# A change to a kernel

A Trainium2 kernel in raw Bass. Each change is traced through the code before it is run; then its result is given, and at the end why.

## The inputs

From the reference program:

~~~python
D_MODEL = 1024
BATCH = 1
SEQ = 512
DEPTH = 2
N_MIXERS = 2
SB_HEADS = 16
SB_HEAD_DIM = D_MODEL // SB_HEADS
Q_BLOCK = 128
HG_EXPAND = 128
HG_HEADS = D_MODEL // HG_EXPAND
HG_KEY_DIM = HG_EXPAND
HG_VAL_DIM = D_MODEL // HG_HEADS
HG_CHUNK = 64
D_FF = 4 * D_MODEL
N_SB = (DEPTH + N_MIXERS - 1) // N_MIXERS
N_HG = DEPTH // N_MIXERS
EPS = 1e-6
CHUNK = 64
CONV_K = 4
GLA_HEADS = 4
GLA_DK = 64
GLA_DV = 128
GLA_QK = GLA_HEADS * GLA_DK
GLA_WIDTH = GLA_HEADS * GLA_DV
GLA_GATE_RANK = 16
GLA_GATE_TEMP = 16.0
DIFF_HEADS = 4
DIFF_DH = 64
DIFF_DV = 2 * DIFF_DH
DIFF_QK = DIFF_HEADS * 2 * DIFF_DH
DIFF_WIDTH = DIFF_HEADS * DIFF_DV
MIX_WIDTH = GLA_WIDTH + DIFF_WIDTH
GLA_CONV_WIDTH = 2 * GLA_QK + GLA_WIDTH
SPLIT_SIZES = (GLA_QK, GLA_QK, GLA_WIDTH, GLA_GATE_RANK, GLA_WIDTH,
               DIFF_QK, DIFF_QK, DIFF_WIDTH, DIFF_WIDTH)
IN_WIDTH = 2 * GLA_QK + 2 * GLA_WIDTH + GLA_GATE_RANK + 2 * DIFF_QK + 2 * DIFF_WIDTH
_drawn_inputs = setup_inputs
def setup_inputs(seed=0):
    out = dict(first_inputs(seed))
    for name, value in second_inputs(seed + 1).items():
        if name != "x":
            out[name + "_2"] = value
    return out
def setup_inputs(seed=0):
    import zlib
    import numpy as np
    out = dict(_drawn_inputs(seed))
    spreads = {}
    factors = {'norm_gains': 2.988,
     'sb_q_gain': 8.0,
     'sb_k_gain': 8.0,
     'hg_norm_gain': 8.0,
     'b_ada_2': 3.701,
     'norm_g_2': 8.0,
     'w_gk_2': 3.286,
     'b_gk_2': 8.0,
     'gla_norm_g_2': 8.0,
     'qn_g_2': 8.0,
     'kn_g_2': 8.0,
     'lam_q1_2': 8.0,
     'lam_k1_2': 8.0,
     'lam_q2_2': 6.952,
     'lam_k2_2': 8.0,
     'diff_norm_g_2': 8.0}
    for name, (base, spread) in spreads.items():
        noise = np.random.default_rng([zlib.crc32(name.encode()), seed]).standard_normal(out[name].shape)
        drawn = base * np.exp(spread * noise) if base else spread * noise
        out[name] = __import__('jax').numpy.asarray(drawn.astype(out[name].dtype))
    for name, factor in factors.items():
        out[name] = (out[name] * factor).astype(out[name].dtype)
    return out
~~~

## The kernel

This version passes the check below. Parts that the changes do not touch are left out, as marked.

~~~python
import math
from contextlib import ExitStack
import numpy as np
import concourse.bass as bass
from concourse import mybir
P = 128
SEQ = 512
D_MODEL = 1024
KT = D_MODEL // P
ST = SEQ // P
D_FF = 4 * D_MODEL
FH = D_FF // 2 // P
# ... lines 13 to 15 left out
DH = 64
PAIRS = D_MODEL // P
HG_HEADS = D_MODEL // P
CHUNK = 64
NCH = SEQ // CHUNK
DIFF_HEADS = 4
GLA_PAIRS = 2
# ... lines 23 to 32 left out
T_ATT_O = T_ATT + 3 * PAIRS
# ... lines 34 to 37 left out
T_B2 = T_MLP1 + 2 * (FH + 2 * KT)
B2_TILES = 1 + 6 * GLA_PAIRS + 4 * DIFF_HEADS + KT
T_END = T_B2 + 2 * B2_TILES
RAW = 4
# ... lines 42 to 50 left out
M_ONES, M_HEADS, M_ID, M_NEGTRI, M_NEGONE, M_MASK = range(6)
R_ID, R_NEGTRI, R_NEGONE, R_MASK = range(4)
# ... lines 53 to 57 left out
    for name, width in [("ng00", KT), ("ng01", KT), ("ng10", KT), ("ng11", KT), ("qg", 1), ("kg", 1), ("hgg", 1),
                        ("c", KT)]:
# ... lines 60 to 62 left out
        for name, width in [("norm_g", KT), ("b_ada", MOD_TILES), ("conv", 4 * KT), ("b_gk", 2), ("gla_g", 1),
                            ("qn", 1), ("kn", 1), ("diff_g", 1), ("lam", 4)]:
# ... lines 65 to 68 left out
class At:
    def __init__(self, rep, j=None, body=0):
        if isinstance(j, int):
            rep, j = rep + j * body, None
        self.rep, self.j, self.body = rep, j, body
    def __add__(self, k):
        return At(self.rep + k, self.j, self.body)
    def of(self, mul, add=0):
        v = self.rep * mul + add
        return v if self.j is None else self.j * (self.body * mul) + v
    @property
    def v(self):
        return self.of(1)
    def map(self, mul, add=0):
        return At(self.rep * mul + add, self.j, self.body * mul)
def build_program(nc, stream, ada_w, x_in, vecs_in, mats_in, lvmask_in, wgk_in, y_out, upto="all"):
    with ExitStack() as ctx:
# ... lines 86 to 116 left out
        ps_g = [psum(f"ps_g{i}", [P, SEQ]) for i in range(2)]
        ps_z = [psum(f"ps_z{i}", [P, SEQ]) for i in range(3)]
# ... lines 119 to 126 left out
        tile_used = sem("tile_used")
        x_ready = sem("x_ready")
# ... lines 129 to 141 left out
        def ev(name):
            if name not in s:
                s[name] = sem(name)
            return s[name]
        def vec(name, k=0):
            return vecs[:, VC[name] + k:VC[name] + k + 1]
        def raw_slot(t):
            return t.rep % (RAW - 1) if t.rep < T_ATT_O else (t.rep - T_ATT_O) % RAW
        def raw_count(t):
            if t.rep < T_ATT_O:
                ring, before, n = RAW - 1, 0, t.rep
            else:
                ring, n = RAW, t.rep - T_ATT_O
                before = T_ATT_O // (RAW - 1) if raw_slot(t) < RAW - 1 else 0
            v = 16 * (before + n // ring + 1)
            return v if t.j is None else t.j * (16 * (t.body // ring)) + v
        def split_hi(act, t):
            act.wait_ge(raw_in[raw_slot(t)], raw_count(t))
            if t.rep >= 2:
                act.wait_ge(tile_used, t.of(1, -1))
            nc.scalar.activation(w_hi[:, t.rep % 2], raw[:, raw_slot(t)], ACT.Copy).then_inc(whi_ready, 1)
        def split_lo(pool, t):
            pool.wait_ge(whi_ready, t.of(1, 1))
            nc.gpsimd.tensor_tensor(w_lo[:, t.rep % 2], raw[:, raw_slot(t)], w_hi[:, t.rep % 2].bitcast(F32),
                                    ALU.subtract).then_inc(wlo_ready, 1)
        def gemm(pe, t, o, rhs, kts, first, last, waits=None, free=None):
            pe.wait_ge(wlo_ready, t.of(1, 1))
            if free:
                pe.wait_ge(*free)
            bank = ps_g[o % 2]
            for n, (k, kk) in enumerate(kts):
                if waits is not None:
                    waits(pe, k)
                hi, lo = rhs(k)
                for m, (w, r) in enumerate([(w_hi, hi), (w_hi, lo), (w_lo, hi)]):
                    ins = nc.tensor.matmul(bank[:], w[:, t.rep % 2, kk], r, start=(first and n == 0 and m == 0),
                                           stop=(last and n == len(kts) - 1 and m == 2))
            if kts[-1][1] == KT - 1:
                ins.then_inc(tile_used, 1)
        def h_rhs(k):
            return h_hi[:, k], h_lo[:, k]
        def a_rhs(k):
            return a_hi(k), a_lo(k)
        ALL = [(k, k) for k in range(KT)]
# ... lines 186 to 195 left out
        def norm_act(act, n, shift=None):
            act.wait_ge(nstat_ready, n + 1)
            act.activation(rstd_x, ps_s[:], ACT.Ln, bias=small[:, 0:1], scale=1.0 / D_MODEL).then_inc(nln_done, 1)
            act.wait_ge(nln_done, n + 1)
            act.activation(rstd_x, rstd_x, ACT.Exp, scale=-0.5).then_inc(nrstd_ready, 1)
            for k in range(KT):
                act.wait_ge(h_tmp, KT * n + k + 1)
                if shift is None:
                    act.activation(h_hi[:, k], tmp_x[k % 2], ACT.Copy).then_inc(hhi_ready, 1)
                else:
                    act.activation(h_hi[:, k], tmp_x[k % 2], ACT.Identity, bias=shift(k)).then_inc(hhi_ready, 1)
        def norm_dve(dve, n, gain, shift=None, tiles_before=0):
            dve.wait_ge(nrstd_ready, n + 1)
            nc.vector.memset(acc[:], 0.0).then_inc(acc_zero, 1)
            if tiles_before:
                dve.wait_ge(tile_used, tiles_before)
            for k in range(KT):
# ... lines 213 to 216 left out
                nc.vector.scalar_tensor_tensor(tmp_x[k % 2], x[:, k], gain(k), rstd_x, ALU.mult,
                                               ALU.mult).then_inc(h_tmp, 1)
# ... lines 219 to 221 left out
        def lo_part(dve, n, k, shift):
            dve.wait_ge(hhi_ready, KT * n + k + 1)
            hi = h_hi[:, k].bitcast(F32)
            if shift is None:
                nc.vector.tensor_tensor(h_lo[:, k], tmp_x[k % 2], hi, ALU.subtract).then_inc(h_ready, 1)
            else:
                nc.vector.scalar_tensor_tensor(h_lo[:, k], tmp_x[k % 2], shift(k), hi, ALU.add,
                                               ALU.subtract).then_inc(h_ready, 1)
# ... lines 230 to 238 stand in the diff
                nc.vector.scalar_tensor_tensor(xd, bank, gate(d), xd, ALU.mult, ALU.add).then_inc(x_ready, 1)
            if squares:
                sum_dve(dve, q)
        def sum_dve(dve, q):
            dve.wait_ge(xsq_ready, q.of(1, 1))
            dve.wait_ge(acc_ready, q.v)
            nc.vector.tensor_tensor(acc[:], acc[:], xsq[q.rep % 2], ALU.add).then_inc(acc_ready, 1)
        def square_act(act, d, r, q):
            act.wait_ge(x_ready, r.of(1, 1))
# ... lines 248 to 250 left out
        def prologue_act(act):
            c3 = small[:, 16:24]
            act.activation(c3, c3, ACT.Exp, scale=-1.0).then_inc(csil_act, 1)
            act.wait_ge(csil_act, 1)
            act.activation(c3, c3, ACT.Ln, bias=1.0).then_inc(csil_act, 1)
# ... lines 256 to 259 left out
        class Unit:
# ... lines 261 to 264 left out
            def act_square(self, act, n, src):
                if n.rep:
                    act.wait_ge(self.stat_ready, n.v)
                act.activation(self.sq, src, ACT.Square).then_inc(self.sq_ready, 1)
# ... lines 269 to 274 left out
            def act_rstd(self, act, n, used, k):
# ... lines 276 to 278 left out
                act.activation(self.rstd, ps_s[:], ACT.Ln, bias=small[:, 0:1],
                               scale=1.0 / self.width).then_inc(self.ln_done, 1)
                act.wait_ge(self.ln_done, n.of(1, 1))
                act.activation(self.rstd, self.rstd, ACT.Exp, scale=-0.5).then_inc(self.rstd_ready, 1)
        class Turn:
# ... lines 284 to 286 left out
            def pe(self, pe, n, src):
# ... lines 288 to 290 left out
                for i in range(ST):
                    ins = nc.tensor.transpose(ps_t[:, i * P:(i + 1) * P], src[:, i * P:(i + 1) * P],
# ... lines 293 to 297 left out
        class LogSig:
# ... lines 299 to 306 left out
            def act(self, act, n):
                act.wait_ge(self.abs_ready, n.of(1, 1))
                act.activation(self.buf, self.buf, ACT.Exp, scale=-1.0).then_inc(self.exp_done, 1)
                act.wait_ge(self.exp_done, n.of(1, 1))
                act.activation(self.buf, self.buf, ACT.Ln, bias=1.0).then_inc(self.ln_ready, 1)
            def dve_min(self, dve, n, src, dst):
                dve.wait_ge(self.ln_ready, n.of(1, 1))
                return nc.vector.scalar_tensor_tensor(dst, src, 0.0, self.buf, ALU.min,
                                                      ALU.subtract).then_inc(self.ready, 1)
# ... lines 316 to 332 left out
        def att_z(pe, a, h):
# ... lines 334 to 338 left out
            for i in (0, 1, 3, 2):
# ... lines 340 to 343 left out
                ins = nc.tensor.matmul(ps_z[c][:, col:col + P], mats_r[:, R_ID], mats_r[:, R_MASK], start=False,
# ... lines 345 to 347 left out
        def att_tri(pe, a, h):
            H = a.map(2, h)
            def add(i, j, last=False):
                (ci, coli), (cj, colj) = Z_AT[i], Z_AT[j]
                w, col = SEQ - P * j, coli + P * (j - i)
                for n, part in enumerate((sp_hi, sp_lo)):
                    ins = nc.tensor.matmul(ps_z[ci][:, col:col + w], mats_r[:, R_NEGTRI if i == j else R_NEGONE],
# ... lines 355 to 367 left out
        def att_pv(pe, a, h):
# ... lines 369 to 373 left out
            for i in range(ST):
                c, col = Z_AT[i]
                w = SEQ - P * i
                ins = nc.tensor.matmul(ps_o[:, P * i:SEQ], vtok[a.rep % 2][:, P * i:P * i + P],
# ... lines 378 to 500 left out
        def pipelined3(eng, step, n):
# ... lines 502 to 506 left out
            step(eng, At(n - 1), At(n - 2), At(n - 3))
            step(eng, None, At(n - 1), At(n - 2))
            step(eng, None, None, At(n - 1))
        def out_steps(eng, step, T, R, Q):
            for d in range(KT):
# ... lines 512 to 520 stand in the diff
        def out_act(act, T, R, Q, squares=True, last=False, begun=False):
            def step(t, d, r, q):
                if not (begun and d.rep == 0):
                    split_hi(act, t + 1)
                if squares:
# ... lines 526 to 532 stand in the diff
            def step(t, d, r, q):
                if not (begun and d.rep == 0):
# ... lines 535 to 541 stand in the diff
            out_steps(dve, lambda t, d, r, q: resid_dve(dve, t, d, r, q, gate, squares), T, R, Q)
        r_b = [scr[:, 8], scr[:, 9]]
        s_b = [scr[:, 10], scr[:, 11]]
        relu_done, asq_ready, ahi_ready, a_ready = ev("relu_done"), ev("asq_ready"), ev("ahi_ready"), ev("a_ready")
# ... lines 546 to 554 left out
        def before(u):
# ... lines 556 to 568 left out
        def modulation_dve(dve, i):
            slot = i.rep % ADA
            dve.wait_ge(ada_in[slot], (i.rep // ADA + 1) * 16 if i.j is None else i.j * 16 + (i.rep // ADA * 16 + 16))
            nc.vector.tensor_tensor(ada_b[slot], ada_b[slot], csil.unsqueeze(2).to_broadcast([P, KT, P]),
                                    ALU.mult).then_inc(ada_mul, 1)
# ... lines 574 to 639 left out
        def ffn_dve(dve, m, T, n, R, Q):
            for half in range(2):
                for quarter in (2 * half, 2 * half + 1):
                    hi, lo = (a_hi0, a_lo0) if quarter % 2 == 0 else (a_hi1, a_lo1)
                    for j in quarter_loop(dve, m, quarter):
                        for k in range(4):
# ... lines 646 to 650 left out
                            dve.wait_ge(a_ready, before(u))
                            nc.vector.tensor_tensor(s_b[k % 2], r_b[k % 2], r_b[k % 2],
                                                    ALU.mult).then_inc(asq_ready, 1)
                            dve.wait_ge(asq_ready, u.of(1, 1))
                            dve.wait_ge(ahi_ready, u.of(1, 1))
                            nc.vector.tensor_tensor(lo[:, at], s_b[k % 2], hi[:, at].bitcast(F32),
                                                    ALU.subtract).then_inc(a_ready, 1)
# ... lines 658 to 664 stand in the diff
            dve.wait_ge(mod_ready, 2 * m + 1)
            g = vecs[:, VC[f"norm_g{m}"]:VC[f"norm_g{m}"] + KT]
            nc.vector.scalar_tensor_tensor(mod[:, m, KT:2 * KT], mod[:, m, KT:2 * KT], 1.0, g, ALU.add,
                                           ALU.mult).then_inc(mod_ready, 1)
# ... lines 669 to 685 left out
        def hg_level_pe(pe, a, n):
# ... lines 687 to 700 left out
            for i in range(ST):
                ts = slice(P * i, P * i + P)
                ins = nc.tensor.matmul(ps_z[n % 3][:, ts], k[:, ts], q[:, ts], start=True, stop=True)
            ins.then_inc(hlev_ready, 1)
        def hg_inter_pe(pe, a):
            def part(bank, col, k, j):
# ... lines 707 to 717 left out
        def hg_pv_pe(pe, a):
# ... lines 719 to 722 left out
            for i in range(ST):
                for j in range(i, ST):
                    s = sd_b[:, P * i:P * i + P] if i == j else si_b[:, P * INTER[i, j]:P * INTER[i, j] + P]
                    ins = nc.tensor.matmul(ps_o[:, P * j:P * j + P], hv[a.rep % 2][:, P * i:P * i + P], s,
# ... lines 727 to 770 left out
        def hg_front_act(act, g, part):
# ... lines 772 to 784 left out
            else:
                n = g.map(3, part - 1)
                dst, done = (qq[par], hqe_ready) if part == 2 else (sg[par], hsg_ready)
# ... lines 788 to 822 left out
        def hg_front_dve(dve, g, part, stage=0):
# ... lines 824 to 830 left out
            bank = ps_g[(part) % 2][:]
# ... lines 832 to 943 left out
        def hg_pool(pool, g, a, b):
# ... lines 945 to 949 left out
            elif a: split_lo(pool, At(T_HG_O + 1))
            for i, l in enumerate([(2, 3), (4, 5), (6, 7)]):
                if a:
                    for k in l:
                        hg_d_pool(pool, a, k)
# ... lines 955 to 996 stand in the diff
        def swish_n(c, it, l):
            return l * len(SWISH) + SWISH.index((c, it)) + 1
        def item_n(it, l, per=1):
            return (l * (GLA_PAIRS if it[0] == "gla" else DIFF_HEADS) + it[1]) * per
        def parity(it):
            return ITEMS.index(it) % 2
        res = [[scr[:, 6 * i + k] for k in range(6)] for i in range(2)]
        cv_b, bls_b, gx_b, glr_b = [scr[:, 12], scr[:, 13]], scr[:, 14], scr[:, 15], scr[:, 16]
        gb_b = [scr2[:, 0], scr2[:, 1]]
        bsq_b, brstd_b, bot_b, bvT_b = (scr2[:, 2 + i] for i in range(4))
        dec_b, ktok_b, vtok_b = scr2[:, 6], scr2[:, 7], [scr2[:, 8], scr2[:, 9]]
        st_b = scr2[:, 10:12].rearrange("p a s -> p (a s)")
        at_b = scr2[:, 6:10]
# ... lines 1010 to 1015 stand in the diff
        gdec_ready, gdec_exp, gdec_end, gk_ready = ev("gdec_ready"), ev("gdec_exp"), ev("gdec_end"), ev("gk_ready")
        gu_ready, gs_ready, go_ready = ev("gu_ready"), ev("gs_ready"), ev("go_ready")
        ds_ready, dmask_ready, dmax_ready, dneg_ready, dexp_ready = (ev("ds_ready"), ev("dmask_ready"),
                                                                     ev("dmax_ready"), ev("dneg_ready"), ev("dexp_ready"))
# ... lines 1020 to 1022 left out
        bog_ready, bohi_ready, bolo_ready = ev("bog_ready"), ev("bohi_ready"), ev("bolo_ready")
        N_BACK = 2 * GLA_PAIRS + DIFF_HEADS
        def out_n(it, m, l):
            return l * N_BACK + (2 * it[1] + m if it[0] == "gla" else 2 * GLA_PAIRS + it[1])
        def reader(tile, l):
            if tile == 0:
                return glr_ready, l + 1
# ... lines 1030 to 1036 stand in the diff
                return bstd_used, nth(STATS, ("qk"[c], ("diff", h)), l).v + 1
            if c == 2:
                return dv_ready, item_n(("diff", h), l) + 1
            return bres_ready, swish_n(c, ("diff", h), l)
        def stat_src(name, it, l):
            t = T_B2 + l * B2_TILES + FIRST_TILE[it]
# ... lines 1043 to 1048 stand in the diff
                it = s[-1]
                if s[0] == "gemm":
                    tile, half = s[1], s[2]
                    gemm(pe, At(T + tile), T + tile, h_rhs, H2 if half else H1, not half, bool(half),
                         h_waits(4 + l) if tile == 0 else None,
                         reader(tile - 2, l) if tile >= 2 and not half else None)
                elif s[0] == "gate":
                    p = s[1]
# ... lines 1057 to 1062 stand in the diff
                    if n.v:
                        pe.wait_ge(b_unit.ln_done, n.v)
                    nc.tensor.matmul(ps_s[:], mats[:, stat_src(s[1], it, l)[1]], bsq_b, start=True,
                                     stop=True).then_inc(b_unit.stat_ready, 1)
                elif s[0] == "turn":
                    src = {"k": res[parity(it)][1], 0: res[parity(it)][2], 1: res[parity(it)][3], "v": bvT_b}[s[1]]
# ... lines 1069 to 1071 left out
                    elif s[1] in (0, 1):
                        pe.wait_ge(bres_ready, swish_n(2 + s[1], it, l))
                    else:
                        pe.wait_ge(dv_ready, item_n(it, l) + 1)
                    if n.v:
                        pe.wait_ge(b_turn.done, n.v)
                    for i in range(ST):
                        ts = slice(P * i, P * i + P)
# ... lines 1080 to 1086 stand in the diff
                            ins = nc.tensor.matmul(
                                ps_z[c % 2][DH * m:DH * m + DH, P * (c // 2):P * (c // 2) + P],
                                ktok_b[r, P * (c // 2) + DH * m:P * (c // 2) + DH * m + DH],
                                vtok_b[m][r, P * (c // 2):P * (c // 2) + P], start=True, stop=True,
                                skip_group_check=True)
                    ins.then_inc(gu_ready, 1)
                elif s[0] == "read":
                    n = item_n(it, l)
                    pe.wait_ge(gs_ready, (n + 1) * NCH)
                    pe.wait_ge(bog_ready, out_n(it, 0, l))
                    pe.wait_ge(bres_ready, swish_n(0, it, l))
                    for m in range(2):
                        r = slice(DH * m, DH * m + DH)
                        for c in range(NCH):
                            cs = slice(CHUNK * c, CHUNK * c + CHUNK)
                            ins = nc.tensor.matmul((ps_o if m == 0 else ps_z[2])[:, cs], st_b[r, P * c:P * c + P],
                                                   res[parity(it)][0][r, cs], start=True, stop=True)
                        ins.then_inc(go_ready, 1)
                elif s[0] == "scores":
                    j, w = s[1], P * (s[1] + 1)
                    pe.wait_ge(bstd_used, nth(STATS, ("k", it), l).v + 1)
                    pe.wait_ge(dexp_ready, (item_n(it, l) * ST + j) * 2)
                    for m in range(2):
                        r = slice(DH * m, DH * m + DH)
                        nc.tensor.matmul(ps_z[m][:, 0:w], res[parity(it)][0][r, P * j:P * j + P],
                                         res[parity(it)][1][r, 0:w], start=True, stop=True).then_inc(ds_ready, 1)
                elif s[0] == "attn":
# ... lines 1114 to 1116 left out
                    for i in range(j + 1):
                        ts = slice(P * i, P * i + P)
                        ins = nc.tensor.transpose(ps_z[2][:, ts], p_b[j % 2][0][:, ts], mats[:, M_ID])
                    ins.then_inc(dturned, 1)
                elif s[0] == "pv":
                    pe.wait_ge(dat_ready, (item_n(it, l) + 1) * ST)
                    pe.wait_ge(bog_ready, out_n(it, 0, l))
                    for i in range(ST):
                        ins = nc.tensor.matmul(ps_o[:, P * i:SEQ], res[parity(it)][2][:, P * i:P * i + P],
                                               at_b[:, i, P * i:SEQ], start=(i == 0), stop=(i == ST - 1))
                    ins.then_inc(dpv_ready, 1)
        def b2_act(act, l):
            T = T_B2 + l * B2_TILES
            for s in STEPS:
                it = s[-1]
                if s[0] == "gemm" and s[2] == 0:
                    split_hi(act, At(T + s[1] + 1))
# ... lines 1134 to 1145 stand in the diff
                    tile = FIRST_TILE[it] + s[1]
                    act.wait_ge(tile_used, T + tile + 1)
                    bank = ps_g[(T + tile) % 2][:]
                    if s[1] < 2:
                        b_unit.act_square(act, nth(STATS, ("qk"[s[1]], it), l), bank)
                    else:
                        n = nth(TURNS, ("v", it), l)
# ... lines 1153 to 1159 stand in the diff
                        act.wait_ge(go_ready, item_n(it, l, 2) + s[1] + 1)
                        b_unit.act_square(act, n, src[:])
# ... lines 1162 to 1168 stand in the diff
                        act.wait_ge(bog_ready, k + 1)
                        act.activation(a_hi0[:, k % N_BACK], bot_b, ACT.Copy).then_inc(bohi_ready, 1)
                elif s[0] == "decay":
                    act.wait_ge(gdec_ready, item_n(it, l) + 1)
                    act.activation(dec_b, dec_b, ACT.Exp, scale=-1.0 / 16).then_inc(gdec_exp, 1)
                    act.wait_ge(gs_ready, item_n(it, l) * NCH)
                    act.activation(sml[:, 0:NCH], gb_b[it[1]][:, CHUNK - 1:SEQ:CHUNK], ACT.Exp,
                                   scale=1.0 / 16).then_inc(gdec_end, 1)
# ... lines 1177 to 1187 left out
        def b2_silu_dve(dve, l, c, it, src):
            dve.wait_ge(bexp_ready, swish_n(c, it, l))
            dst = res[parity(it)][c]
            scale = float(DH) ** -0.5 if it[0] == "gla" and c == 0 else 1.0
# ... lines 1192 to 1207 stand in the diff
                        cs = slice(CHUNK * c, CHUNK * c + CHUNK)
                        nc.vector.tensor_tensor_scan(gb_b[p][:, cs], mats[:, M_ONES, 0:CHUNK], gx_b[:, cs], 0.0,
                                                     ALU.mult, ALU.add).then_inc(gb_ready, 1)
                elif s[0] == "evac" and (it[0] == "gla" or s[1] == 3):
                    tile, c = FIRST_TILE[it] + s[1], s[1]
# ... lines 1213 to 1245 stand in the diff
                    dve.wait_ge(b_unit.rstd_ready, n + 1)
                    if s[1] in ("q", "k"):
                        gain = vec(f"qn{l}") if s[1] == "q" else small[:, 3 + l:4 + l]
                        nc.vector.scalar_tensor_tensor(res[parity(it)]["qk".index(s[1])], src[:], gain, brstd_b,
                                                       ALU.mult, ALU.mult).then_inc(bstd_used, 1)
                        continue
                    m = s[1] if it[0] == "gla" else 0
                    k = out_n(it, m, l)
                    gain = vec(f"gla_g{l}") if it[0] == "gla" else small[:, 5 + l:6 + l]
                    dve.wait_ge(bolo_ready, k)
                    nc.vector.scalar_tensor_tensor(bot_b, src[:], gain, brstd_b, ALU.mult,
                                                   ALU.mult).then_inc(bstd_used, 1)
# ... lines 1258 to 1270 stand in the diff
                    nc.vector.tensor_tensor(k, k, dec_b, ALU.mult).then_inc(gk_ready, 1)
                elif s[0] == "update":
                    n = item_n(it, l)
# ... lines 1274 to 1276 left out
                    for c in range(NCH):
# ... lines 1278 to 1280 left out
                        else:
                            dve.wait_ge(gs_ready, n * NCH + c)
                            nc.vector.scalar_tensor_tensor(st_b[:, P * c:P * c + P], st_b[:, P * (c - 1):P * c],
                                                           sml[:, c:c + 1], u, ALU.mult, ALU.add).then_inc(gs_ready, 1)
                elif s[0] == "scores":
                    j, w = s[1], P * (s[1] + 1)
                    for m in range(2):
# ... lines 1288 to 1290 left out
                        nc.vector.memset(ps_z[m][0:CHUNK, w - CHUNK:w], NEG).then_inc(dmask_ready, 1)
                        dve.wait_ge(dmask_ready, n + 1)
                        nc.vector.reduce_max(sml[:, 16 + k:17 + k], ps_z[m][:, 0:w], AX.X).then_inc(dmax_ready, 1)
                        dve.wait_ge(dmax_ready, n + 1)
                        nc.vector.tensor_scalar(sml[:, 24 + k:25 + k], sml[:, 16 + k:17 + k], -1.0, None,
                                                ALU.mult).then_inc(dneg_ready, 1)
# ... lines 1297 to 1301 left out
                    nc.vector.tensor_scalar(sml[:, 41 + 2 * j:42 + 2 * j], sml[:, 41 + 2 * j:42 + 2 * j],
                                            sml[:, 48 + l:49 + l], None, ALU.mult).then_inc(dscale_ready, 1)
                    p0, p1 = p_b[j % 2][0][:, 0:w], p_b[j % 2][1][:, 0:w]
                    nc.vector.tensor_scalar(p0, p0, sml[:, 40 + 2 * j:41 + 2 * j], None, ALU.mult).then_inc(dp_ready, 1)
                    dve.wait_ge(dp_ready, n + 1)
                    dve.wait_ge(dscale_ready, n + 1)
                    nc.vector.scalar_tensor_tensor(p0, p1, sml[:, 41 + 2 * j:42 + 2 * j], p0, ALU.mult,
                                                   ALU.add).then_inc(dattn_ready, 1)
                elif s[0] == "attn":
# ... lines 1311 to 1313 left out
                    nc.vector.tensor_copy(at_b[:, 0:j + 1, P * j:P * j + P],
                                          ps_z[2][:, 0:P * (j + 1)].rearrange("p (i q) -> p i q", q=P)
                                          ).then_inc(dat_ready, 1)
        def b2_pool(pool, l):
            T = T_B2 + l * B2_TILES
# ... lines 1319 to 1324 stand in the diff
                    pool.wait_ge(gk_ready, item_n(it, l))
                    g = blocks(gb_b[it[1]], CHUNK)
                    nc.gpsimd.tensor_tensor(blocks(dec_b, CHUNK), g,
                                            g[:, :, CHUNK - 1:CHUNK].to_broadcast([P, NCH, CHUNK]),
# ... lines 1329 to 1335 left out
        def _(sp):
# ... lines 1337 to 1356 left out
            for k in range(KT):
                sp.wait_ge(x_ready, R_LAST[upto] - KT + k + 1)
# ... lines 1359 to 1361 left out
        def _(pe):
# ... lines 1363 to 1367 left out
            out_pe(pe, T_ATT_O, 0, KT, lambda e, k: e.wait_ge(olo_ready, 2 * PAIRS) if k == KT - 1 else None)
# ... lines 1369 to 1371 left out
            if on("hg"):
                norm_pe(pe, 2)
                pipelined3(pe, hg_pe, HG_HEADS)
                out_begun_pe(pe, T_HG_O, 3 * KT, lambda e, k: e.wait_ge(holo_ready, k + 1), OUT_C)
            if on("mlp1"):
                norm_pe(pe, 3)
                ffn_pe(pe, 1, T_MLP1, 3, 4 * KT, 4 * KT)
# ... lines 1379 to 1386 stand in the diff
            act.wait_ge(matr_ready, 6)
            prologue_act(act)
            for k in range(KT):
# ... lines 1390 to 1400 left out
            if on("hg"):
                norm_act(act, 2)
                pipelined3(act, hg_act, HG_HEADS)
                out_act(act, T_HG_O, 3 * KT, 3 * KT, begun=True)
            if on("mlp1"):
                norm_act(act, 3)
                ffn_act(act, 1, T_MLP1, 3, 4 * KT, 4 * KT)
# ... lines 1408 to 1414 stand in the diff
            nc.vector.memset(small[:, 0:1], EPS).then_inc(matr_ready, 1)
            dve.wait_ge(const_in, 64)
            nc.vector.tensor_copy(mats_r[:], mats[:, M_ID:M_ID + 4]).then_inc(matr_ready, 1)
            nc.vector.tensor_scalar(small[:, 1:2], vec("kg"), float(DH) ** -0.5, None, ALU.mult).then_inc(matr_ready, 1)
            c = vecs[:, VC["c"]:VC["c"] + KT]
            absolute(small[:, 16:24], c).then_inc(matr_ready, 1)
            for l in range(2):
# ... lines 1422 to 1425 left out
                nc.vector.tensor_tensor(sml[:, 52 + 2 * l:54 + 2 * l], q, k, ALU.mult).then_inc(matr_ready, 1)
# ... lines 1427 to 1434 left out
            nc.vector.tensor_tensor(csil, c, small[:, 16:24], ALU.mult).then_inc(csil_dve, 1)
            dve.wait_ge(csil_act, 4)
            for l in range(2):
                nc.vector.tensor_scalar(sml[:, 60:61], sml[:, 56 + 2 * l:57 + 2 * l], LAM_INIT[l], None,
                                        ALU.add).then_inc(lam_ready, 1)
# ... lines 1440 to 1464 left out
        def _(pool):
# ... lines 1466 to 1470 left out
            if on("hg"):
                pipelined3(pool, hg_pool, HG_HEADS)
                out_pool(pool, T_HG_O, 3 * KT, 3 * KT, begun=True)
            if on("mlp1"):
# ... lines 1475 to 1481 stand in the diff
        return np.stack(picked)
    def ffn(w1, w2):
        out = []
        for half in range(2):
            out.append(tiles(w1, [half * FH * P + P * i for i in range(FH)]))
            rows = w2[half * FH * P:(half + 1) * FH * P]
            up, down = tiles(rows[:D_MODEL], [P * d for d in range(KT)]), tiles(rows[D_MODEL:], [P * d for d in range(KT)])
# ... lines 1489 to 1538 left out
~~~

## The check

Each version is built for the chip and then run in the instruction-level simulator with its race detector on. The run must end, and the outputs must be finite and agree with the reference within bounds. A version can fail by a data race, a semaphore race, a deadlock, NaN or inf, wrong values, a read of memory that it has not written, or a refusal by the build. The simulator fills memory that was never written with NaN and refuses most reads of bytes that still belong to an earlier tile.

## Change 1, to the kernel above

~~~diff
--- before.py
+++ after.py
@@ -230,9 +230,9 @@
         def h_waits(n):
             return lambda pe, k: pe.wait_ge(h_ready, KT * n + k + 1)
         xsq = [scr[:, 12], scr[:, 13]]
-        def resid_dve(dve, t, d, r, q, gate=None, squares=True):
+        def resid_dve(dve, t, d, r, q, gate=None, squares=True, down=False):
             dve.wait_ge(tile_used, t.of(1, 1))
-            xd, bank = x[:, d.v], ps_g[d.rep % 2][:]
+            xd, bank = x[:, d.v], ps_g[(d if down else t).rep % 2][:]
             if gate is None:
                 nc.vector.tensor_tensor(xd, bank, xd, ALU.add).then_inc(x_ready, 1)
             else:
@@ -512,9 +512,9 @@
                 step(At(T + d), At(d), At(R + d), At(Q + d))
         def out_begun_pe(pe, T, R, ready, kts):
             for d in range(2):
-                gemm(pe, At(T + d), d, a_rhs, kts, False, True, ready)
+                gemm(pe, At(T + d), T + d, a_rhs, kts, False, True, ready)
             for d in range(2, KT):
-                gemm(pe, At(T + d), d, a_rhs, ALL, True, True, None, (x_ready, R + d - 1))
+                gemm(pe, At(T + d), T + d, a_rhs, ALL, True, True, None, (x_ready, R + d - 1))
         def out_pe(pe, T, R, Q, waits):
             out_steps(pe, lambda t, d, r, q: gemm(pe, t, d.rep, a_rhs, ALL, True, True, waits,
                                                   (x_ready, r.of(1, -1)) if r.rep else None), T, R, Q)
@@ -526,7 +526,7 @@
                     square_act(act, d, r, q)
             if last:
                 for d in range(KT - 1):
-                    step(At(T + d), None, None, None)
+                    step(At(T + d), At(d), None, None)
             else:
                 out_steps(act, step, T, R, Q)
         def out_pool(pool, T, R, Q, last=False, begun=False):
@@ -535,7 +535,7 @@
                     split_lo(pool, t + 1)
             if last:
                 for d in range(KT - 1):
-                    step(At(T + d), None, None, None)
+                    step(At(T + d), At(d), None, None)
             else:
                 out_steps(pool, step, T, R, Q)
         def out_dve(dve, T, R, Q, gate=None, squares=True):
@@ -658,7 +658,7 @@
                 with dve.Fori(0, KT // 2) as j:
                     for k in range(2):
                         t, d, r, q = ffn_down_tile(T, R, Q, half, j, k)
-                        resid_dve(dve, t + 1, d, r, q, None, half == 1)
+                        resid_dve(dve, t + 1, d, r, q, None, half == 1, True)
             dve.wait_ge(ada_used, MOD_TILES * (m + 1))
             nc.vector.tensor_tensor(mod[:, m], ps_t[:, 0:MOD_TILES], vecs[:, VC[f"b_ada{m}"]:VC[f"b_ada{m}"] + MOD_TILES],
                                     ALU.add).then_inc(mod_ready, 1)
@@ -955,42 +955,57 @@
                 if g: split_lo(pool, t + (i + 2))
         ITEMS = [("gla", p) for p in range(GLA_PAIRS)] + [("diff", h) for h in range(DIFF_HEADS)]
         FIRST_TILE = {it: 1 + 6 * it[1] if it[0] == "gla" else 1 + 6 * GLA_PAIRS + 4 * it[1] for it in ITEMS}
-        GLA_BACK = [[("decay",)], [("turn", "k")], [("turn", 0)], [("turn", 1)], [("update",)], [("read",)],
-                    [("stat", 0)], [("stat", 1)]]
-        DIFF_BACK = [[("scores", 0)], [("scores", 1)], [("attn", 0), ("scores", 2)], [("attn", 1), ("scores", 3)],
-                     [("attn", 2)], [("attn", 3)], [("pv",)], [("stat", "o")]]
+        OWN = {"gla": {}, "diff": {1: [("evac", 0)], 2: [("stat", "q")], 3: [("evac", 1)], 4: [("stat", "k")],
+                                   5: [("evac", 2)], 6: [("turn", "v")], 7: [("evac", 3)], 8: [("evac2", 3)],
+                                   9: [("evac3", 3)]}}
+        for _c in range(6):
+            for _i, _name in enumerate(("evac", "evac2", "evac3")):
+                OWN["gla"].setdefault(2 * _c + 1 + _i, []).insert(0, (_name, _c))
+        BACK = {("gla", "gla"): {0: [("decay",)], 1: [("decay2",)], 2: [("turn", 0)], 4: [("turn", 1)],
+                                 6: [("turn", "k")], 8: [("update",)], 10: [("read",), ("square", 0)],
+                                 11: [("stat", 0), ("square", 1)], 12: [("olo", 0)], 13: [("stat", 1)],
+                                 14: [("olo", 1)]},
+                ("gla", "diff"): {0: [("decay",)], 1: [("decay2",), ("turn", 0)], 2: [("turn", 1)],
+                                  3: [("turn", "k")], 4: [("update",)], 6: [("read",), ("square", 0)],
+                                  7: [("stat", 0), ("square", 1)], 8: [("olo", 0)], 9: [("stat", 1)],
+                                  10: [("olo", 1)]},
+                ("diff", "diff"): {0: [("scores", 0)], 1: [("scores", 1)], 2: [("attn", 0), ("scores", 2)],
+                                   4: [("attn", 1), ("scores", 3)], 5: [("attn", 2)], 7: [("attn", 3)],
+                                   8: [("pv",), ("square", "o")], 9: [("stat", "o")], 10: [("olo", "o")]}}
+        DRAIN = [[(0, 0, 3)], [(1, 0, 3)], [(0, 3, 5), (1, 3, 4)], [], [(1, 4, 6)], [(0, 5, 7)], [], [(1, 6, 7)]]
         def schedule():
             steps = [("gemm", 0, 0), ("gemm", 0, 1), ("gate_in",)]
+            left = {}
             before = None
             for it in ITEMS + [None]:
-                back = [] if before is None else (GLA_BACK if before[0] == "gla" else DIFF_BACK)
+                n = 0 if it is None else (12 if it[0] == "gla" else 8)
+                due = [list(left.get(i, [])) for i in range(16)]
+                if before:
+                    back = BACK[before[0], it[0] if it else "diff"]
+                    for i in back:
+                        due[i] += [s + (before,) for s in back[i]]
+                if it:
+                    for i in OWN[it[0]]:
+                        due[i] += [s + (it,) for s in OWN[it[0]][i]]
+                    if it[0] == "gla":
+                        due[2].append(("gate", it[1]))
+                        due[3].insert(0, ("gate2", it[1]))
+                for half in range(n):
+                    steps.append(("gemm", FIRST_TILE[it] + half // 2, half % 2))
+                    steps += due[half]
+                left = {i - n: due[i] for i in range(n, 16) if due[i]}
                 if it is None:
-                    steps += [s + (before,) for part in back for s in part]
-                    break
-                n = 6 if it[0] == "gla" else 4
-                late = []
-                for half in range(2 * n):
-                    tile = half // 2
-                    steps.append(("gemm", FIRST_TILE[it] + tile, half % 2))
-                    if half % 2 == 0:
-                        steps += late
-                        late = []
-                    else:
-                        steps.append(("evac", tile, it))
-                        if it[0] == "diff":
-                            late = {0: [("stat", "q", it)], 1: [("stat", "k", it)], 2: [("turn", "v", it)],
-                                    3: []}[tile]
-                    if half == 1 and before is None:
-                        steps += [("gate", 0), ("gate", 1)]
-                    for i, part in enumerate(back):
-                        if (i + 1) * 2 * n // 8 - 1 == half:
-                            steps += [s + (before,) for s in part]
+                    steps.append(("split",))
+                    for i in range(16):
+                        if i < len(DRAIN):
+                            steps += [("out",) + d for d in DRAIN[i]]
+                        steps += due[i]
                 before = it
             return steps
         STEPS = schedule()
         STATS = [s[1:] for s in STEPS if s[0] == "stat"]
         TURNS = [s[1:] for s in STEPS if s[0] == "turn"]
-        SWISH = [s[1:] for s in STEPS if s[0] == "evac" and (s[2][0] == "gla" or s[1] == 3)]
+        SWISH = [s[1:] for s in STEPS if s[0] == "evac3"]
         SILUS = [s if s[0] == "gate" else s[1:] for s in STEPS if s[0] == "gate" or s[1:] in SWISH and s[0] == "evac"]
         def nth(order, key, l):
             return At(l * len(order) + order.index(key))
@@ -1010,6 +1025,7 @@
         p_b = [[scr2[:, 10 + 2 * j + m] for m in range(2)] for j in range(2)]
         b_ls, b_turn = LogSig("b_ls", bls_b), Turn("b_turn")
         b_unit = Unit("b_unit", M_HEADS, DH, bsq_b, brstd_b)
+        cv_first = ev("cv_first")
         bstd_used, bexp_ready, bres_ready, cv_done, dv_ready = (ev("bstd_used"), ev("bexp_ready"), ev("bres_ready"),
                                                                 ev("cv_done"), ev("dv_ready"))
         glr_ready, gate_ready, gx_ready, gb_ready = ev("glr_ready"), ev("gate_ready"), ev("gx_ready"), ev("gb_ready")
@@ -1030,7 +1046,7 @@
             if tile < FIRST_TILE["diff", 0]:
                 p, c = divmod(tile - 1, 6)
                 if c < 4:
-                    return cv_done, (l * GLA_PAIRS + p) * 16 + 4 * c + 4
+                    return cv_done, (l * GLA_PAIRS + p) * 12 + 3 * c + 3
                 return bres_ready, swish_n(c, ("gla", p), l)
             h, c = divmod(tile - FIRST_TILE["diff", 0], 4)
             if c < 2:
@@ -1043,6 +1059,10 @@
             if name in ("q", "k"):
                 return ps_g[(t + "qk".index(name)) % 2], M_HEADS, DH
             return (ps_z[2] if name == 1 else ps_o), M_ONES, P
+        def conv_tile(c, it):
+            return {0: it[1], 1: 2 + it[1], 2: 4 + 2 * it[1], 3: 5 + 2 * it[1]}[c]
+        def silu_src(c, it, l):
+            return cv_b[c % 2] if it[0] == "gla" and c < 4 else ps_g[(T_B2 + l * B2_TILES + FIRST_TILE[it] + c) % 2][:]
         def b2_pe(pe, l):
             T = T_B2 + l * B2_TILES
             for s in STEPS:
@@ -1057,6 +1077,11 @@
                     pe.wait_ge(glr_ready, l + 1)
                     nc.tensor.matmul(ps_z[p][:], wgk[:, l, P * p:P * p + P], glr_b[0:GATE_RANK], start=True,
                                      stop=True).then_inc(gate_ready, 1)
+                elif s[0] == "out":
+                    d, k0, k1 = s[1:]
+                    tile = B2_TILES - KT + d
+                    gemm(pe, At(T + tile), T + tile, a_rhs, ALL[k0:k1], k0 == 0, False,
+                         lambda e, k: e.wait_ge(bolo_ready, l * N_BACK + k + 1), reader(tile - 2, l) if k0 == 0 else None)
                 elif s[0] == "stat":
                     n = nth(STATS, s[1:], l)
                     pe.wait_ge(b_unit.sq_ready, n.v + 1)
@@ -1080,7 +1105,7 @@
                         ins = nc.tensor.transpose(ps_t[:, ts], src[:, ts], mats[:, M_ID])
                     ins.then_inc(b_turn.turned, 1)
                 elif s[0] == "update":
-                    pe.wait_ge(b_turn.done, nth(TURNS, (1, it), l).v + 1)
+                    pe.wait_ge(b_turn.done, nth(TURNS, ("k", it), l).v + 1)
                     for c in range(NCH):
                         r = slice(CHUNK * (c % 2), CHUNK * (c % 2) + CHUNK)
                         for m in range(2):
@@ -1134,12 +1159,25 @@
                 elif s[0] == "gate_in":
                     act.wait_ge(tile_used, T + 1)
                     act.activation(glr_b[0:GATE_RANK], ps_g[T % 2][0:GATE_RANK], ACT.Copy).then_inc(glr_ready, 1)
+                elif s[0] == "split":
+                    split_hi(act, At(T + B2_TILES - KT + 1))
                 elif s[0] == "gate":
+                    p = s[1]
+                    act.wait_ge(gate_ready, l * 2 + p + 1)
+                    act.wait_ge(gb_ready, (l * 2 + p) * NCH)
+                    act.activation(gx_b, ps_z[p][:], ACT.Identity, bias=vec(f"b_gk{l}", p)).then_inc(gx_ready, 1)
                     b_ls.act(act, nth(SILUS, s, l))
                 elif s[0] == "evac" and (it[0] == "gla" or s[1] == 3):
-                    n = nth(SILUS, s[1:], l)
-                    b_ls.act(act, n)
-                    act.wait_ge(b_ls.ready, n.v + 1)
+                    c = s[1]
+                    if c < 4 and it[0] == "gla":
+                        act.wait_ge(tile_used, T + FIRST_TILE[it] + c + 1)
+                        if swish_n(c, it, l) > 2:
+                            act.wait_ge(bres_ready, swish_n(c, it, l) - 2)
+                        act.activation(cv_b[c % 2], ps_g[(T + FIRST_TILE[it] + c) % 2][:], ACT.Copy,
+                                       scale=vec(f"conv{l}", 3 * KT + conv_tile(c, it))).then_inc(cv_first, 1)
+                    b_ls.act(act, nth(SILUS, s[1:], l))
+                elif s[0] == "evac2":
+                    act.wait_ge(b_ls.ready, nth(SILUS, s[1:], l).v + 1)
                     dst = res[parity(it)][s[1]]
                     act.activation(dst, dst, ACT.Exp).then_inc(bexp_ready, 1)
                 elif s[0] == "evac":
@@ -1153,7 +1191,7 @@
                         if n.v:
                             act.wait_ge(b_turn.turned, n.v)
                         act.activation(bvT_b, bank, ACT.Copy).then_inc(dv_ready, 1)
-                elif s[0] == "stat":
+                elif s[0] == "square":
                     n = nth(STATS, s[1:], l)
                     src, mat, width = stat_src(s[1], it, l)
                     if s[1] in (0, 1):
@@ -1162,7 +1200,9 @@
                     elif s[1] == "o":
                         act.wait_ge(dpv_ready, item_n(it, l) + 1)
                         b_unit.act_square(act, n, src[:])
-                    b_unit.width = width
+                elif s[0] == "stat":
+                    n = nth(STATS, s[1:], l)
+                    b_unit.width = stat_src(s[1], it, l)[2]
                     b_unit.act_rstd(act, n, bstd_used, n.v)
                     if s[1] not in ("q", "k"):
                         k = out_n(it, s[1] if it[0] == "gla" else 0, l)
@@ -1192,16 +1232,14 @@
             nc.vector.scalar_tensor_tensor(dst, dst, scale, src, ALU.mult, ALU.mult).then_inc(bres_ready, 1)
         def b2_dve(dve, l):
             T = T_B2 + l * B2_TILES
-            held = None
             for s in STEPS:
                 it = s[-1]
                 if s[0] == "gate":
                     p, n = s[1], nth(SILUS, s, l)
-                    dve.wait_ge(gate_ready, l * 2 + p + 1)
-                    dve.wait_ge(gb_ready, (l * 2 + p) * NCH)
-                    nc.vector.tensor_scalar(gx_b, ps_z[p][:], vec(f"b_gk{l}", p), None, ALU.add).then_inc(gx_ready, 1)
                     dve.wait_ge(gx_ready, l * 2 + p + 1)
                     b_ls.dve_abs(dve, n, gx_b)
+                elif s[0] == "gate2":
+                    p, n = s[1], nth(SILUS, ("gate", s[1]), l)
                     b_ls.dve_min(dve, n, gx_b, gx_b)
                     dve.wait_ge(b_ls.ready, n.v + 1)
                     for c in range(NCH):
@@ -1213,33 +1251,22 @@
                     n = nth(SILUS, (c, it), l)
                     bank = ps_g[(T + tile) % 2]
                     dve.wait_ge(tile_used, T + tile + 1)
-                    src = bank[:]
+                    src = silu_src(c, it, l)
                     if it[0] == "gla" and c < 4:
-                        src = cv_b[c % 2]
-                        feat = {0: it[1], 1: 2 + it[1], 2: 4 + 2 * it[1], 3: 5 + 2 * it[1]}[c]
-                        done = (l * GLA_PAIRS + it[1]) * 16 + 4 * c
-                        for tap in range(4):
-                            wt = vec(f"conv{l}", (3 - tap) * KT + feat)
-                            if tap == 0:
-                                if swish_n(c, it, l) > 2:
-                                    dve.wait_ge(bres_ready, swish_n(c, it, l) - 2)
-                                ins = nc.vector.tensor_scalar(src, bank[:], wt, None, ALU.mult)
-                            else:
-                                dve.wait_ge(cv_done, done + tap)
-                                ins = nc.vector.scalar_tensor_tensor(src[:, tap:SEQ], bank[:, 0:SEQ - tap], wt,
-                                                                     src[:, tap:SEQ], ALU.mult, ALU.add)
-                            ins.then_inc(cv_done, 1)
-                        if held:
-                            b2_silu_dve(dve, *held)
-                        dve.wait_ge(cv_done, done + 4)
-                    elif held:
-                        b2_silu_dve(dve, *held)
+                        dve.wait_ge(cv_first, (l * GLA_PAIRS + it[1]) * 4 + c + 1)
+                        done = (l * GLA_PAIRS + it[1]) * 12 + 3 * c
+                        for tap in range(1, 4):
+                            if tap > 1:
+                                dve.wait_ge(cv_done, done + tap - 1)
+                            nc.vector.scalar_tensor_tensor(src[:, tap:SEQ], bank[:, 0:SEQ - tap],
+                                                           vec(f"conv{l}", (3 - tap) * KT + conv_tile(c, it)),
+                                                           src[:, tap:SEQ], ALU.mult, ALU.add).then_inc(cv_done, 1)
+                        dve.wait_ge(cv_done, done + 3)
                     b_ls.dve_abs(dve, n, src)
-                    b_ls.dve_min(dve, n, src, res[parity(it)][c])
-                    held = (l, c, it, src)
-                    if c == 3 and it[0] == "diff" or c == 5:
-                        b2_silu_dve(dve, *held)
-                        held = None
+                elif s[0] == "evac2":
+                    b_ls.dve_min(dve, nth(SILUS, s[1:], l), silu_src(s[1], it, l), res[parity(it)][s[1]])
+                elif s[0] == "evac3":
+                    b2_silu_dve(dve, l, s[1], it, silu_src(s[1], it, l))
                 elif s[0] == "stat":
                     n = nth(STATS, s[1:], l).v
                     src = stat_src(s[1], it, l)[0]
@@ -1258,13 +1285,15 @@
                     dve.wait_ge(bstd_used, n + 1)
                     z = res[parity(it)][4 + m] if it[0] == "gla" else res[parity(it)][3]
                     nc.vector.tensor_tensor(bot_b, bot_b, z, ALU.mult).then_inc(bog_ready, 1)
+                elif s[0] == "olo":
+                    k = out_n(it, s[1] if it[0] == "gla" else 0, l)
                     dve.wait_ge(bohi_ready, k + 1)
                     nc.vector.tensor_tensor(a_lo0[:, k % N_BACK], bot_b, a_hi0[:, k % N_BACK].bitcast(F32),
                                             ALU.subtract).then_inc(bolo_ready, 1)
                 elif s[0] == "turn":
                     dst = {"k": ktok_b, 0: vtok_b[0], 1: vtok_b[1], "v": res[parity(it)][2]}[s[1]]
                     b_turn.dve(dve, nth(TURNS, s[1:], l), dst)
-                elif s[0] == "decay":
+                elif s[0] == "decay2":
                     dve.wait_ge(gdec_exp, item_n(it, l) + 1)
                     dve.wait_ge(bres_ready, swish_n(1, it, l))
                     k = res[parity(it)][1]
@@ -1319,6 +1348,8 @@
             for s in STEPS:
                 if s[0] == "gemm" and s[2] == 0:
                     split_lo(pool, At(T + s[1] + 1))
+                elif s[0] == "split":
+                    split_lo(pool, At(T + B2_TILES - KT + 1))
                 elif s[0] == "decay":
                     it = s[-1]
                     pool.wait_ge(gb_ready, (l * 2 + it[1] + 1) * NCH)
@@ -1379,8 +1410,8 @@
             for l in range(2 if on("all") else 0):
                 norm_pe(pe, 4 + l)
                 b2_pe(pe, l)
-                out_pe(pe, T_B2 + l * B2_TILES + B2_TILES - KT, (6 + l) * KT, (5 + l) * KT,
-                       lambda e, k: e.wait_ge(bolo_ready, (l + 1) * N_BACK) if k == KT - 1 else None)
+                out_begun_pe(pe, T_B2 + l * B2_TILES + B2_TILES - KT, (6 + l) * KT,
+                             lambda e, k: e.wait_ge(bolo_ready, (l + 1) * N_BACK), ALL[KT - 1:])
         @block.scalar
         def _(act):
             act.preload_act_table_set(EXP_LN)
@@ -1408,7 +1439,7 @@
             for l in range(2 if on("all") else 0):
                 norm_act(act, 4 + l, lambda k: mod[:, l, k:k + 1])
                 b2_act(act, l)
-                out_act(act, T_B2 + l * B2_TILES + B2_TILES - KT, (6 + l) * KT, (5 + l) * KT, l == 0, l == 1)
+                out_act(act, T_B2 + l * B2_TILES + B2_TILES - KT, (6 + l) * KT, (5 + l) * KT, l == 0, l == 1, True)
         @block.vector
         def _(dve):
             nc.vector.memset(acc[:], 0.0).then_inc(acc_zero, 1)
@@ -1475,7 +1506,7 @@
                 ffn_pool(pool, 1, T_MLP1, 3, 4 * KT, 4 * KT)
             for l in range(2 if on("all") else 0):
                 b2_pool(pool, l)
-                out_pool(pool, T_B2 + l * B2_TILES + B2_TILES - KT, (6 + l) * KT, (5 + l) * KT, l == 1)
+                out_pool(pool, T_B2 + l * B2_TILES + B2_TILES - KT, (6 + l) * KT, (5 + l) * KT, l == 1, True)
 def lay_out(np, a):
     def tiles(w, cols):
         picked = [w[:, c:c + P].reshape(KT, P, P).transpose(1, 0, 2).reshape(P, KT * P) for c in cols]
~~~

### Trace

1. Hunks in order.
- `resid_dve` takes its `ps_g` bank from `t` unless `down`; `ffn_dve` passes `down=True`.
- `out_begun_pe` selects banks by `T + d`.
- `out_act` and `out_pool` pass `At(d)` on the last path.
- `schedule()` is rebuilt: OWN, BACK, DRAIN, a `left` carry, and steps evac2, evac3, gate2, square, olo, decay2, split, out.
- New semaphore `cv_first`; `cv_done` falls from 16 to 12 per GLA item.
- PE gains "out" and update waits for turn "k".
- ACT gains split, the gate bias into `gx_b`, and conv tap 0 into `cv_b`.
- DVE loses `held`. Pool gains split.
- The B2 output projection now uses the begun form.

2. Bank parity. `B2_TILES` = 1+12+16+8 = 37, so the output tiles begin at T+29, whose parity changes with the layer. "out" uses `T + tile` with tile 29 or 30, `out_begun_pe` uses the same sums, and `resid_dve` reads `t.rep % 2`: they agree. The attention projection still writes bank `d.rep % 2`, which needs T_ATT_O even. For hg, the begun gemms are among left-out lines; nothing printed contradicts an even T_HG_O. The FFN keeps `d`.

3. Does every k-tile of output tiles 0 and 1 occur once? DRAIN gives d=0: 0-3, 3-5, 5-7; d=1: 0-3, 3-4, 4-6, 6-7. `ALL[KT - 1:]` adds k=7. `start` falls only on k0=0, and `tile_used` rises only when `kts[-1][1] == KT - 1`, once per tile. The two groups lie in different banks.

4. Weight splits. The gemm of tile 28 splits T+29. "split" splits T+30, waiting for `tile_used` T+29, which tile 28 gives. `out_act` and `out_pool` then skip `d.rep == 0`, whose `t + 1` is T+30, and resume at T+31. On the last path `At(d)` supplies the `.rep` that the test needs. No split is repeated or missed.

5. Banks at the drain. Tile 29 waits `reader(27)`: dv_ready of diff 3. Tile 30 waits `reader(28)`: bres_ready from evac3 of diff 3. That evac3 sits at half 9, carried to drain index 1. Could PE block DVE there? DVE runs evac2, scores 0, evac3; PE issued scores 0 at index 0, before out(1). No cycle.

6. LogSig's single buffer. On DVE in a GLA item: half 1 abs c=0; half 2 min c=0 and then the gate abs; half 3 gate2 (inserted first) and then abs c=1. Each min precedes the next abs, and `SILUS` lists gate and evac in that order. c=5 gives abs at 11 and min at 12, carried to half 0 of the next item, before its first abs. ACT's evac2 waits `b_ls.ready` n+1, given by DVE's evac2. Counts match.

7. Conv. ACT copies with a per-partition scale from `vec`, a legal pointer operand, and waits `tile_used` and `bres_ready` at swish_n-2 before rewriting `cv_b[c % 2]`. For gla 1, c=0, swish_n is 7, so it waits 5: c=0 to 4 of gla 0 are done, including c=2, the last user of the slot. DVE waits cv_first (l*2+p)*4+c+1, then taps 1 to 3 count 3c+1 to 3c+3, each later tap waiting for its predecessor. `reader` waits for 3c+3; since the taps follow the ACT read, that covers both readers of the bank.

8. Gate. PE writes `ps_z[p]` after only `glr_ready`. Gate 1 has moved to gla 1 half 2; is `ps_z[1]` in use? The update of gla 0, its next writer, is at half 8. That update waits for turn "k" from DVE, which waited gx_ready for gate 1 at half 2, so the ACT read of `ps_z[1]` is over. In layer 1 the normalised input depends on all of layer 0. `gx_b` is protected by `gb_ready` (l*2+p)*8.

9. Turns now go 0, 1, k (halves 2, 4, 6, or 1, 2, 3 beside a diff item). Waiting for k's count includes 0 and 1. `ktok_b` and `vtok_b` are rewritten by DVE only after `turned`, behind the previous update on PE's in-order matmuls.

10. Square order must equal stat order. gla to gla: square 0 at 10, stat 0 then square 1 at 11, stat 1 at 13, which is diff 0 half 1. There the carry comes before evac 0, the q square. In diff 0: stat q 2, stat k 4, square 0 at 6, stat 0 then square 1 at 7, stat 1 at 9, carried to diff 1 half 1, again before evac 0. diff: square o at 8, stat o at 9. All agree. olo k precedes stat k+1, so `bot_b` is free by `bolo_ready`.

11. Riskiest: stat 1 of gla 1 now reads `ps_z[2]` on DVE at diff 1 half 1, while attn 0 of diff 0 transposes into `ps_z[2]` at half 2. Scores 0, which makes attn 0's probabilities, runs on DVE at half 0, before that read, so that dependence alone would not order them. The attn wait lines are left out. However, PE's gemm at half 2 is tile 18 and waits `reader(16)`, `bres_ready` of diff 0's evac3. The carried list is due[9] = stat 1 and then evac3. On DVE the stat's second multiply waits `bstd_used` n+1, so the `ps_z[2]` read has completed before that evac3 starts. PE is held and the suspicion falls.

12. Other reuse. `read` of gla 1 (diff 0 half 6) waits bog_ready 2, so gla 0's stat 1 at half 1 is past. `pv` waits bog_ready 4. The carried gla stats read z in `res[..][5]`, which diff items never write. Diff 0 overwrites `res[0][0]` at half 2 after PE's stat q, which comes behind `read`. `p_b[0]` aliases `st_b`, but its first exp follows PE scores, issued after `read`. `at_b` aliases the decay and turn buffers; its first write follows attn 0, after gla 1's update.

13. Waits in the main gemm loop. GLA tile c+2 at half 2c+4 needs c's last step, at most half 2c+3. Diff tiles need stat q at 2, stat k at 4, evac 2 at 5 and evac3 at carried 1, each before the demanding gemm. ACT's stat waits for DVE's bog_ready, and DVE needs only the rstd that ACT posted just before. No cycle is found.

14. Forecast: the printed counts, orders and banks agree. The riskiest access is the `ps_z[2]` reuse of step 11, closed by the gemm's `reader(tile - 2, l)` wait. Remaining doubt lies in left-out wait lines and hg's begun gemms. A pass is expected.

Verdict before the run: it passes the check (chance of passing: 77 in 100).

### Result

The version deadlocked.

~~~text
DeadlockException: Deadlock detected!
simulate(): machine quiescent with 17 timeline(s) still parked — deadlock:
  core 0 I-10154: parked on SemWait { wait: SyncWait { sync_type: semaphore, id: 203, ant_name: Some("b_unit_stat_ready"), wait_mode: sem_ge_imm, wait_value: Some(15), wait_reg: None }, receive_overhead_ns: 4 }
  core 0 I-13911: parked on SemWait { wait: SyncWait { sync_type: semaphore, id: 205, ant_name: Some("b_unit_rstd_ready"), wait_mode: sem_ge_imm, wait_value: Some(15), wait_reg: None }, receive_overhead_ns: 11 }
  core 0 I-15552: parked on SemWait { wait: SyncWait { sync_type: semaphore, id: 113, ant_name: Some("whi_ready"), wait_mode: sem_ge_imm, wait_value: Some(232), wait_reg: None }, receive_overhead_ns: 35 }
[cut]
~~~

## Trying a fix

The printed part of the message shows `b_unit_stat_ready` short of 15, `b_unit_rstd_ready` short of 15 and `whi_ready` short of 232; the rest is cut. In layer 0 the fifteenth stat is diff 2's `("stat", "o")`: its index 9 is carried to drain index 1. There the matmul order is `("out", 1, 0, 3)` first, then `due[1]`. That gemm is tile 30 and waits `reader(28)`, `bres_ready` from diff 3's evac3. The same `due[1]` puts evac3 behind the stat on DVE, which waits for ACT's rstd, which waits for the stat matmul behind the gemm. The new `DRAIN` line closes this cycle, which step 5 missed. Pool is likely ahead, waiting for the next split. The first part of tile 30 must follow `due[1]`; moving that entry alone keeps `reader` and every other order.

~~~diff
--- before.py
+++ after.py
@@ -973,5 +973,5 @@
                                    4: [("attn", 1), ("scores", 3)], 5: [("attn", 2)], 7: [("attn", 3)],
                                    8: [("pv",), ("square", "o")], 9: [("stat", "o")], 10: [("olo", "o")]}}
-        DRAIN = [[(0, 0, 3)], [(1, 0, 3)], [(0, 3, 5), (1, 3, 4)], [], [(1, 4, 6)], [(0, 5, 7)], [], [(1, 6, 7)]]
+        DRAIN = [[(0, 0, 3)], [], [(1, 0, 3), (0, 3, 5), (1, 3, 4)], [], [(1, 4, 6)], [(0, 5, 7)], [], [(1, 6, 7)]]
         def schedule():
             steps = [("gemm", 0, 0), ("gemm", 0, 1), ("gate_in",)]
~~~

The stat matmul of diff 2 is now issued before tile 30 waits for evac3, so ACT and DVE can reach it. Each k-tile still occurs once, the `start` part still comes first, and the later parts need only `bolo_ready` counts up to 7, given by drain index 2. The bank wait stays. What remains is a fault that the deadlock hid, in the rest of the drain or in layer 1, behind left-out wait lines; it weighs less. Chance of passing: 87 in 100.

The patched version passed the check.

The run confirms that issuing the first part of tile 30 after `due[1]` removes the deadlock, in both layers of the simulated program; the patched version was not run on a chip. It cures the fault. It gives up the early start: tile 30's first three k-tiles no longer come ahead of diff 2's stat o and scores 1. Placing `steps += due[i]` ahead of the out steps would also open the cycle.

## Why change 1 failed

The deciding rule is in the code: each engine walks `STEPS` in order with blocking semaphore waits, so a wait must not stand ahead of an instruction that its own producer needs. A chip would hang too: the Trainium skill's page on hangs names unsatisfiable waits, and the PSUM page keeps matmuls in program order. Before the change, `out_pe` began only after every step of `b2_pe`, so the matmul of every stat had already been issued.

The trace in hindsight. Step 5 went wrong. It asked the right question, "Could PE block DVE there?", and answered "DVE runs evac2, scores 0, evac3", leaving out stat o of diff 2, which stands between scores 0 and evac3. It looked only at whether diff 3's own steps needed PE, and concluded "No cycle."

Step 11 had written the deciding fact, "The carried list is due[9] = stat 1 and then evac3", and used that order as protection. The list carried into the drain has the same form. Step 13 recounted only the main loop, where the waiting gemm comes at half 2, after PE has issued the carried stat. Its "each before the demanding gemm" does not hold in the drain, where the first part of tile 30 comes ahead of the evac3 it waits for, so its "No cycle is found" and step 14's claim that the orders agree are false too.

In the drain the loop prints `("out",) + d` ahead of `steps += due[i]`, so writing out index 1 for PE, ACT and DVE would have shown the cycle. The patched version moves the waiting step to index 2, which is the place the main loop gives its gemm.

To carry over. When a change interleaves new waiting steps into a list that several engines walk in order, expand each merged slot, carried steps included, per engine. For each new wait, check that nothing ahead of its producer needs, directly or through another engine, an instruction behind the wait.
